# A change to a kernel

A Trainium2 kernel in raw Bass. Each change is traced through the code before it is run; then its result is given, and at the end why.

## The inputs

From the reference program:

~~~python
D_MODEL = 1024
BATCH = 1
SEQ = 1024
DEPTH = 1
CHUNK = 64
NORM_EPS = 1e-6
MIX_WIDTH = D_MODEL
POOL_WIDTH = MIX_WIDTH // 2
POOL_WINDOWS = (2, 4, 8, 16)
POOL_GROUPS = len(POOL_WINDOWS)
POOL_GROUP_DIM = POOL_WIDTH // POOL_GROUPS
GDN_HEAD_DIM = 128
GDN_WIDTH = MIX_WIDTH - POOL_WIDTH
GDN_HEADS = GDN_WIDTH // GDN_HEAD_DIM
CONV_WIDTH = 4
SPLIT_POINTS = (POOL_WIDTH, POOL_WIDTH + GDN_WIDTH, POOL_WIDTH + 2 * GDN_WIDTH, POOL_WIDTH + 3 * GDN_WIDTH, POOL_WIDTH + 4 * GDN_WIDTH, POOL_WIDTH + 4 * GDN_WIDTH + GDN_HEADS)
IN_PROJ_COLS = POOL_WIDTH + 4 * GDN_WIDTH + 2 * GDN_HEADS
PEER_HEADS = 8
PEER_N_KEYS = 128
PEER_N_EXPERTS = PEER_N_KEYS * PEER_N_KEYS
PEER_QUERY_DIM = 256
PEER_HALF = PEER_QUERY_DIM // 2
PEER_TOPK = 16
PEER_TOKEN_BLOCK = 128
kernel_name = "hybrid_pool_gdn_peer_block"
~~~

The reference program's inputs, by name, type and shape:

~~~text
x: float32 [1, 1024, 1024]
norm_mix_gain: float32 [1, 1024]
w_in: float32 [1, 1024, 2568]
conv_w: float32 [1, 4, 1536]
a_log: float32 [1, 4]
dt_bias: float32 [1, 4]
gdn_out_gain: float32 [1, 128]
w_pool: float32 [1, 4, 128, 128]
b_pool: float32 [1, 4, 128]
pool_scale: float32 [1, 512]
w_out: float32 [1, 1024, 1024]
norm_ffn_gain: float32 [1, 1024]
peer_w_query: float32 [1, 1024, 2048]
peer_sub_keys_1: float32 [1, 8, 128, 128]
peer_sub_keys_2: float32 [1, 8, 128, 128]
peer_expert_u: float32 [1, 16384, 1024]
peer_expert_v: float32 [1, 16384, 1024]
norm_final_gain: float32 [1024]
~~~

## The kernel

This version passes the check below. Parts that the changes do not touch are left out, as marked.

~~~python
from contextlib import ExitStack, contextmanager
import numpy as np
import concourse.bass as bass
from concourse import mybir
P = 128
SEQ, DM = 1024, 1024
TILES = SEQ // P
DB = DM // P
CHUNK = 64
HALF = 512
HEADS = 4
HD = 128
POOL_WINDOWS = (2, 4, 8, 16)
PAD = 16
TAPS = 4
EPS = 1e-6
PHEADS, NKEYS, TOPK = 8, 128, 16
QD = 2 * P
PICKS = PHEADS * TOPK
LEVELS = (2, 4, 8, 16, 32)
RING = 8
FRONT = 4
PASS = 2
UNITS = 16
Z_UNIT = UNITS
GROWTH = ([(0, u) for u in (*range(12), Z_UNIT, Z_UNIT + 1, Z_UNIT + 2, Z_UNIT + 3, *range(12, 16))] +
          [(1, u) for u in (*range(12), Z_UNIT, Z_UNIT + 1, *range(12, 16))])
GROWN = len(GROWTH)
PASS_FIRST = [GROWTH.index((0, 0)), GROWTH.index((1, 0)), GROWN]
FIRST_WINDOW = PHEADS - 3
ZW = 2 * P + 4
LOW = -3.0e38
WORK = 9888 - 1024
EXTRA = 3110
DIAGS = 8
class Chain:
    def __init__(self, engine, sem):
        self.engine, self.sem, self.base, self.n = engine, sem, 0, 0
    def mark(self, instruction):
        self.n += 1
        instruction.then_inc(self.sem, 1)
    def settle(self):
        self.engine.wait_ge(self.sem, self.base + self.n)
    def link(self, instruction):
        self.mark(instruction)
        self.settle()
    @contextmanager
    def loop(self, first, end, links):
        base, n = self.base, self.n
        with self.engine.Fori(first, end) as i:
            if links:
                self.base, self.n = i * links + (base + n - first * links), 0
            yield i
            assert self.n - (0 if links else n) == links, f"the body makes {self.n} links"
        self.base, self.n = base, n + (end - first) * links
class Cut:
    def __init__(self, ap):
        self.ap, self.at = ap, 0
    def __call__(self, cols):
        self.at += cols
        assert self.at <= self.ap.shape[1], (self.at, self.ap.shape)
        return self.ap[:, self.at - cols:self.at]
def constants():
    j, i = np.arange(P)[:, None], np.arange(P)[None, :]
    same = (j // CHUNK) == (i // CHUNK)
    level = np.where(j == i, len(LEVELS) + 2, 0)
    for n, s in enumerate((1,) + LEVELS):
        level = level + (n + 1) * ((j // (2 * s) == i // (2 * s)) & (j % (2 * s) < s) & (i % (2 * s) >= s))
    cols = [j == i, np.broadcast_to(np.arange(TOPK), (P, TOPK)), (j % CHUNK) == i[:, :CHUNK], np.ones((P, P)), level, same & (j <= i), same & (j > i)]
    for w in POOL_WINDOWS:
        cols.append(np.broadcast_to(1.0 / np.minimum(np.arange(PAD) + 1, w), (P, PAD)))
    return np.concatenate([c.astype(np.float32) for c in cols], axis=1)
N_KEPT = P + TOPK + CHUNK
N_MARKS = 2 * P
N_MASKS = 2 * P + len(POOL_WINDOWS) * PAD
def build(nc, a, out):
    F32, I32, U32 = mybir.dt.float32, mybir.dt.int32, mybir.dt.uint32
    ALU, ACT, AX = mybir.AluOpType, mybir.ActivationFunctionType, mybir.AxisListType
    PE, V, A, G = nc.tensor, nc.vector, nc.scalar, nc.gpsimd
    ds = bass.ds
    top = ExitStack()
    def sb(name, cols, dtype=F32):
        return top.enter_context(nc.sbuf_tensor(name, [P, cols], dtype))[:, :]
    def sem(name):
        return top.enter_context(nc.semaphore(name))
    def per_head(ap):
        return ap.rearrange("p (h c) -> p h c", h=HEADS)
    def over_heads(ap):
        return ap.unsqueeze(1).to_broadcast([P, HEADS, P])
    def over_cols(ap, cols=P):
        return ap.unsqueeze(2).to_broadcast([ap.shape[0], ap.shape[1], cols])
    with top:
        bank = [top.enter_context(nc.psum_tensor(f"bank{n}", [P, HALF], F32))[:, :] for n in range(8)]
        vc = Chain(V, sem("vector_chain"))
        kept = sb("kept", N_KEPT)
        ident, iota, pair_ident = kept[:, 0:P], kept[:, P:P + TOPK], kept[:, P + TOPK:]
        x_all = sb("x_all", TILES * DM)
        gain_cols = sb("gain_cols", 2 * DB)
        stat = sb("stat", 32)
        eps_col = sb("eps_col", 1)
        late = sb("late", 2 * 8 * DM)
        ring_mem = sb("ring_mem", RING * 2 * DM + EXTRA)
        work = sb("work", WORK)
        w_out = x_all
        w_score = late
        FS, PW = FRONT * P, PASS * P
        qkv_t = late[:, 0:12 * FS]
        z_all = ring_mem[:, 0:TILES * HALF]
        o_all = ring_mem[:, TILES * HALF:2 * TILES * HALF]
        hn_t = ring_mem[:, 2 * TILES * HALF:2 * TILES * HALF + DB * SEQ]
        TH = TILES * HEADS
        lasting = Cut(work)
        marks = lasting(N_MARKS)
        ones, level = marks[:, 0:P], marks[:, P:]
        log_dec, log_sum, beta, beta_dec, dec_end = (lasting(TH) for _ in range(5))
        out_gain = lasting(2)[:, 0:1]
        o_stat = [lasting(8) for _ in range(2)]
        ends = [lasting(4) for _ in range(2)]
        grow = Cut(ring_mem[:, RING * 2 * DM:])
        hn_now = grow(DB * PW)
        raw_now, sum_now, unit_now = (grow(PAD + PW) for _ in range(3))
        w_pool_now, history, small = grow(P), grow(62), grow(56)
        mix = Cut(work[:, lasting.at:])
        masks = mix(2 * P)
        causal, after = masks[:, 0:P], masks[:, P:2 * P]
        inv_count = late[:, 12 * SEQ - 2 * P:12 * SEQ - 2 * P + len(POOL_WINDOWS) * PAD]
        b_pool, pool_scale = small[:, 48:52], small[:, 52:56]
        per_head_in = mix(8)
        a_log, dt_bias = per_head_in[:, 0:4], per_head_in[:, 4:8]
        ab_all = mix(TILES * 8)
        pool_t = o_all[:, 0:4 * FS]
        def kept_history(u):
            if u < 12:
                return history[:, 3 * u:3 * u + 3]
            n = POOL_WINDOWS[u - 12] - 1
            return history[:, 36 + n - (u - 11):36 + n - (u - 11) + n]
        early = Cut(late[:, 0:12 * SEQ])
        wz, gain_mix, hn, junk = early(DB * 2 * ZW), early(DM), early(DM), early(DM)
        hn_tile = [early(DM) for _ in range(4)]
        wc = [late[:, 12 * SEQ + n * DM:12 * SEQ + (n + 1) * DM] for n in range(4)]
        wc_in = [sem(f"wc_in{n}") for n in range(4)]
        x_in = [sem(f"x_in{n}") for n in range(TILES - 2)]
        x_first_in, x_second_in, eps_set, const_in, wz_in, small_in, gains_in = (
            sem(n) for n in ("x_first_in", "x_second_in", "eps_set", "const_in", "wz_in", "small_in", "gains_in"))
        sq_made, ms_made, root_made, rstd_made = (sem(n) for n in ("sumsq_made", "mean_made", "root_made", "rstd_made"))
        hn_made, turned, tile_kept, z_made, z_kept, hn_kept = (
            sem(n) for n in ("hn_made", "hn_turned", "hn_tile_kept", "z_made", "z_kept", "hn_kept"))
        ORDER = (0, 4, 1, 5, 2, 6, 3, 7)
        PAIRS = TILES // 2
        def z_banks(p):
            return bank[(2, 6)[p % 2]], bank[(3, 7)[p % 2]], bank[4 + p % 2]
        with nc.Block() as block:
            @block.sync
            def _(sp):
                sp.dma_start(x_all[:, 0:DM], a["x"][0:P, :]).then_inc(x_first_in, 16)
                sp.dma_start(gain_mix, a["gain_mix"].partition_broadcast(P)).then_inc(const_in, 16)
                sp.dma_start(kept, a["constants"][:, 0:N_KEPT]).then_inc(const_in, 16)
                sp.dma_start(x_all[:, ORDER[1] * DM:(ORDER[1] + 1) * DM], a["x"][ORDER[1] * P:(ORDER[1] + 1) * P, :]).then_inc(x_second_in, 16)
                sp.dma_start(wz, a["wz"]).then_inc(wz_in, 16)
                for t in ORDER[2:]:
                    sp.dma_start(x_all[:, t * DM:(t + 1) * DM], a["x"][t * P:(t + 1) * P, :]).then_inc(x_in[ORDER.index(t) - 2], 16)
                sp.dma_start(marks, a["constants"][:, N_KEPT:N_KEPT + N_MARKS]).then_inc(small_in, 16)
                sp.dma_start(masks, a["constants"][:, N_KEPT + N_MARKS:N_KEPT + N_MARKS + 2 * P]).then_inc(small_in, 16)
                sp.dma_start(inv_count, a["constants"][:, N_KEPT + N_MARKS + 2 * P:]).then_inc(small_in, 16)
                sp.dma_start(small, a["per_channel"]).then_inc(small_in, 16)
                sp.dma_start(per_head_in, a["per_head"].partition_broadcast(P)).then_inc(small_in, 16)
                sp.dma_start(out_gain, a["out_gain"]).then_inc(small_in, 16)
                sp.dma_start(gain_cols, a["gain_cols"]).then_inc(gains_in, 16)
                for s in range(4):
                    sp.dma_start(wc[s], a["wc"][4 + s, :, :]).then_inc(wc_in[s], 16)
            @block.scalar
            def _(act):
                def root_mean(n):
                    if n > 1:
                        act.wait_ge(x_in[n - 2], 16)
                    A.activation(junk, x_all[:, ORDER[n] * DM:(ORDER[n] + 1) * DM], ACT.Square, accum_out=stat[:, n:n + 1]).then_inc(sq_made, 1)
                    act.wait_ge(ms_made, n + 1)
                    A.activation(stat[:, n + 16:n + 17], stat[:, n + 8:n + 9], ACT.Sqrt).then_inc(root_made, 1)
                def keep(n):
                    act.wait_ge(turned, n + 1)
                    if n > 3:
                        act.wait_ge(z_made, (n - 4) // 2 + 1)
                        act.wait_ge(hn_kept, n - 3)
                    A.activation(hn_tile[n % 4][:, 0:HALF], bank[0], ACT.Copy)
                    A.activation(hn_tile[n % 4][:, HALF:DM], bank[1], ACT.Copy).then_inc(tile_kept, 1)
                def keep_z(p):
                    act.wait_ge(z_made, p + 1)
                    first, second, other = z_banks(p)
                    t = ORDER[2 * p]
                    A.activation(z_all[:, t * HALF:t * HALF + 2 * P], first[:, 0:2 * P], ACT.Copy)
                    A.activation(ab_all[:, t * 8:t * 8 + 4], first[:, 2 * P:ZW], ACT.Copy)
                    A.activation(ab_all[:, t * 8 + 4:t * 8 + 8], second[:, 0:4], ACT.Copy)
                    A.activation(z_all[:, t * HALF + 2 * P:(t + 1) * HALF], second[:, 4:ZW], ACT.Copy)
                    t = ORDER[2 * p + 1]
                    if t >= FRONT + PASS:
                        A.activation(z_all[:, t * HALF + 2 * P:(t + 1) * HALF], other[:, 8:8 + 2 * P], ACT.Copy)
                    A.activation(ab_all[:, t * 8:t * 8 + 8], other[:, 0:8], ACT.Copy).then_inc(z_kept, 1)
                act.wait_ge(eps_set, 1)
                A.activation(stat[:, 31:32], eps_col, ACT.Sqrt)
                act.wait_ge(x_first_in, 16)
                root_mean(0)
                act.wait_ge(x_second_in, 16)
                root_mean(1)
                for n in range(TILES):
                    keep(n)
                    if n + 2 < TILES:
                        root_mean(n + 2)
                    if n > 2 and n % 2 == 1:
                        keep_z((n - 3) // 2)
                keep_z(PAIRS - 1)
            @block.vector
            def _(dve):
                def mean(n):
                    dve.wait_ge(sq_made, n + 1)
                    V.tensor_scalar(stat[:, n + 8:n + 9], stat[:, n:n + 1], 1.0 / DM, EPS, ALU.mult, ALU.add).then_inc(ms_made, 1)
                def scale(n):
                    dve.wait_ge(root_made, n + 1)
                    V.reciprocal(stat[:, n + 24:n + 25], stat[:, n + 16:n + 17]).then_inc(rstd_made, 1)
                def norm(n):
                    dve.wait_ge(rstd_made, n + 1)
                    if n > 0:
                        dve.wait_ge(turned, n)
                    V.scalar_tensor_tensor(hn, x_all[:, ORDER[n] * DM:(ORDER[n] + 1) * DM], stat[:, n + 24:n + 25],
                                           gain_mix, ALU.mult, ALU.mult).then_inc(hn_made, 1)
                V.memset(eps_col, EPS).then_inc(eps_set, 1)
                mean(0)
                scale(0)
                dve.wait_ge(const_in, 32)
                norm(0)
                mean(1)
                scale(1)
                for n in range(1, TILES):
                    norm(n)
                    if n + 1 < TILES:
                        mean(n + 1)
                        scale(n + 1)
            @block.tensor
            def _(pe):
                def turn(n):
                    pe.wait_ge(hn_made, n + 1)
                    if n > 0:
                        pe.wait_ge(tile_kept, n)
                    for d in range(DB):
                        m = PE.transpose(bank[d // 4][:, (d % 4) * P:(d % 4 + 1) * P], hn[:, d * P:(d + 1) * P], ident)
                    m.then_inc(turned, 1)
                def project_z(p, half):
                    if half == 0:
                        pe.wait_ge(tile_kept, 2 * p + 2)
                        if p > 1:
                            pe.wait_ge(z_kept, p - 1)
                    first, second, other = z_banks(p)
                    cols = slice(2 * P, 2 * P + 8) if ORDER[2 * p + 1] < FRONT + PASS else slice(2 * P, 2 * ZW)
                    n = cols.stop - cols.start
                    for d in range(half * 4, half * 4 + 4):
                        at = hn_tile[2 * p % 4][:, d * P:(d + 1) * P]
                        w = wz[:, 2 * d * ZW:2 * (d + 1) * ZW]
                        PE.matmul(first[:, 0:ZW], at, w[:, 0:ZW], start=(d == 0), stop=(d == DB - 1))
                        PE.matmul(second[:, 0:ZW], at, w[:, ZW:], start=(d == 0), stop=(d == DB - 1))
                        m = PE.matmul(other[:, 0:n], hn_tile[(2 * p + 1) % 4][:, d * P:(d + 1) * P], w[:, cols], start=(d == 0), stop=(d == DB - 1))
                    if half == 1:
                        m.then_inc(z_made, 1)
                pe.wait_ge(const_in, 32)
                turn(0)
                turn(1)
                turn(2)
                pe.wait_ge(wz_in, 16)
                for p in range(PAIRS):
                    project_z(p, 0)
                    if 2 * p + 3 < TILES:
                        turn(2 * p + 3)
                    project_z(p, 1)
                    if 2 * p + 4 < TILES:
                        turn(2 * p + 4)
            @block.gpsimd
            def _(pool):
                for n in range(TILES):
                    pool.wait_ge(tile_kept, n + 1)
                    G.tensor_copy(hn_t.rearrange("p (d s) -> p d s", d=DB)[:, :, ORDER[n] * P:(ORDER[n] + 1) * P],
                                  hn_tile[n % 4].rearrange("p (d s) -> p d s", d=DB)).then_inc(hn_kept, 1)
        spare, rest = Cut(late[:, 12 * FS:12 * SEQ]), Cut(work[:, lasting.at + mix.at:])
        square = [spare(FS)]
        raw = [spare(PAD + FS) for _ in range(2)]
        root = [spare(FS) for _ in range(2)]
        y = [spare(PAD + FS) for _ in range(2)]
        square.append(spare(FS))
        spare(192)
        diff = [spare(FS) for _ in range(2)]
        w_pool = spare(4 * P)
        front_tile = work[:, lasting.at + DM:lasting.at + DM + HALF]
        SOON = 14
        BEGUN = 4
        sp_a, sp_b, sp_c = (rest(TH) for _ in range(3))
        exp_sum = sp_a
        b_raw = ab_all.rearrange("p (t c) -> p t c", t=TILES)[:, :, 0:HEADS]
        a_raw = ab_all.rearrange("p (t c) -> p t c", t=TILES)[:, :, HEADS:2 * HEADS]
        def by_tile(ap):
            return ap.rearrange("p (t h) -> p t h", t=TILES)
        def over_tiles(ap):
            return ap.unsqueeze(1).to_broadcast([P, TILES, HEADS])
        w_out_in = sem("w_out_in")
        pool_w_in, proj_made, raw_kept, sums_made, silu_made, pooled, pool_kept, pads_made = (
            sem(n) for n in ("pool_w_in", "proj_made", "raw_kept", "sums_made", "silu_made", "pooled", "pool_kept", "pads_made"))
        kept_tiles = nc.dram_tensor("kept_tiles", (3, TILES, 2, P, 2 * P), F32).ap()
        z_tiles = nc.dram_tensor("z_tiles", (TILES, 2, P, 2 * P), F32).ap()
        pool_tiles = nc.dram_tensor("pool_tiles", (TILES, P, HALF), F32).ap()
        hn_tiles = nc.dram_tensor("hn_tiles", ((TILES - FRONT) // PASS, P, DB * PW), F32).ap()
        z_silu, z_stored, pool_stored, qkv_stored, hn_stored = (sem(n) for n in ("z_silu", "z_stored", "pool_stored", "qkv_stored", "hn_stored"))
        square_made, square_sum, norm_root, normed = (sem(n) for n in ("square_made", "square_sum", "norm_root", "qk_normed"))
        soft_in, soft_e, soft_l, dec_made, sums_done, exps_done = (
            sem(n) for n in ("softplus_in", "softplus_exp", "softplus_log", "log_decay_made", "decay_sums_made", "decay_exps_made"))
        with nc.Block() as block:
            @block.sync
            def _(sp):
                sp.dma_start(w_pool, a["w_pool"]).then_inc(pool_w_in, 16)
                for n in range((TILES - FRONT) // PASS):
                    first = FS + n * PW
                    sp.dma_start(hn_tiles[n, :, :].rearrange("p (d s) -> p d s", d=DB),
                                 hn_t.rearrange("p (d s) -> p d s", d=DB)[:, :, first:first + PW]).then_inc(hn_stored, 16)
                def store_kept(u):
                    if u < 8:
                        sp.wait_ge(normed, u + 1)
                    else:
                        sp.wait_ge(silu_made, u + 1)
                    b, h = u % 4 // 2, u % 2
                    sp.dma_start(kept_tiles[u // 4, 1:FRONT, b, :, h * P:(h + 1) * P].rearrange("t p k -> p t k"),
                                 qkv_t[:, u * FS + P:(u + 1) * FS].rearrange("p (t k) -> p t k", t=FRONT - 1)).then_inc(qkv_stored, 16)
                sp.dma_start(w_out, a["w_out"]).then_inc(w_out_in, 16)
                for u in range(4, UNITS):
                    sp.wait_ge(proj_made, u - 3)
                    sp.dma_start(wc[u % 4], a["wc"][(u + 4) % UNITS, :, :]).then_inc(wc_in[u % 4], 16)
                    if u in (8, 9, 10):
                        sp.wait_ge(z_silu, 3)
                        b, tiles = ((0, slice(0, FRONT)), (1, slice(0, FRONT)), (1, slice(FRONT + PASS, TILES)))[u - 8]
                        sp.dma_start(z_tiles[tiles, b, :, :].rearrange("t p k -> p t k"),
                                     z_all.rearrange("p (t k) -> p t k", t=TILES)[:, tiles, b * 2 * P:(b + 1) * 2 * P]).then_inc(z_stored, 16)
                    if u >= 8:
                        store_kept(u - 8)
                for u in range(8, 12):
                    store_kept(u)
                sp.wait_ge(z_stored, 16 * 3)
            @block.tensor
            def _(pe):
                def project(u):
                    pe.wait_ge(wc_in[u % 4], 16 * (u // 4 + 1))
                    if u > 3:
                        pe.wait_ge(raw_kept, u - 3)
                    for d in range(DB):
                        m = PE.matmul(bank[u % 4], wc[u % 4][:, d * P:(d + 1) * P], hn_t[:, d * SEQ:d * SEQ + FS],
                                      start=(d == 0), stop=(d == DB - 1))
                    m.then_inc(proj_made, 1)
                def second(u):
                    if u < 8:
                        pe.wait_ge(square_made, u + 1)
                        if u > 1:
                            pe.wait_ge(norm_root, u - 1)
                        PE.matmul(bank[4 + u % 2], ones, square[u % 2], start=True, stop=True).then_inc(square_sum, 1)
                    elif u >= 12:
                        g = u - 12
                        pe.wait_ge(pool_w_in, 16)
                        pe.wait_ge(sums_made, u + 1)
                        if g > 1:
                            pe.wait_ge(pool_kept, g - 1)
                        PE.matmul(bank[4 + g % 2], w_pool[:, g * P:(g + 1) * P], diff[g % 2], start=True, stop=True).then_inc(pooled, 1)
                project(0)
                project(1)
                pe.wait_ge(small_in, 96)
                pe.wait_ge(dec_made, 1)
                PE.matmul(bank[6][:, 0:TH], causal, log_dec, start=True, stop=True)
                PE.matmul(bank[6][:, TH:2 * TH], after, log_dec, start=True, stop=True).then_inc(sums_done, 1)
                for u in range(2, SOON):
                    project(u)
                    second(u - 2)
                pe.wait_ge(wc_in[SOON % 4], 16 * (SOON // 4 + 1))
                pe.wait_ge(raw_kept, SOON - 3)
                for d in range(BEGUN):
                    m = PE.matmul(bank[SOON % 4], wc[SOON % 4][:, d * P:(d + 1) * P], hn_t[:, d * SEQ:d * SEQ + FS],
                                  start=(d == 0), stop=(d == DB - 1))
                if BEGUN == DB:
                    m.then_inc(proj_made, 1)
                second(SOON - 2)
            @block.scalar
            def _(act):
                def keep_raw(u):
                    act.wait_ge(proj_made, u + 1)
                    if u > 1:
                        act.wait_ge(sums_made, u - 1)
                    old = kept_history(u)
                    A.activation(old, bank[u % 4][:, FS - old.shape[1]:], ACT.Copy)
                    A.activation(raw[u % 2][:, PAD:], bank[u % 4], ACT.Copy).then_inc(raw_kept, 1)
                def silu(u):
                    act.wait_ge(sums_made, u + 1)
                    at = qkv_t[:, u * FS:(u + 1) * FS]
                    A.activation(at, y[u % 2][:, PAD:], ACT.Silu).then_inc(silu_made, 1)
                    if u < 8:
                        act.wait_ge(silu_made, u + 1)
                        if u > 1:
                            act.wait_ge(square_sum, u - 1)
                        A.activation(square[u % 2], at, ACT.Square).then_inc(square_made, 1)
                def norm_sqrt(u):
                    act.wait_ge(square_sum, u + 1)
                    if u > 1:
                        act.wait_ge(normed, u - 1)
                    A.activation(root[u % 2], bank[4 + u % 2], ACT.Sqrt, bias=eps_col).then_inc(norm_root, 1)
                act.wait_ge(small_in, 96)
                A.activation(stat[:, 0:HEADS], a_log, ACT.Exp).then_inc(soft_e, 1)
                A.activation(by_tile(beta), b_raw, ACT.Exp, scale=-1.0).then_inc(soft_e, 1)
                act.wait_ge(soft_in, 1)
                A.activation(sp_b, sp_b, ACT.Exp).then_inc(soft_e, 1)
                act.wait_ge(soft_e, 3)
                A.activation(sp_c, sp_b, ACT.Ln, bias=1.0).then_inc(soft_l, 1)
                act.wait_ge(pads_made, 1)
                keep_raw(0)
                keep_raw(1)
                act.wait_ge(sums_done, 1)
                A.activation(exp_sum, bank[6][:, 0:TH], ACT.Exp)
                A.activation(dec_end, bank[6][:, TH:2 * TH], ACT.Exp).then_inc(exps_done, 1)
                silu(0)
                for u in range(2, SOON):
                    keep_raw(u)
                    if u - 1 < 12:
                        silu(u - 1)
                    if 2 <= u < 4:
                        part = z_all[:, (u - 2) * DM:(u - 1) * DM]
                        A.activation(part, part, ACT.Silu).then_inc(z_silu, 1)
                    if u == 4:
                        part = z_all.rearrange("p (t k) -> p t k", t=TILES)[:, FRONT + PASS:, 2 * P:]
                        A.activation(part, part, ACT.Silu).then_inc(z_silu, 1)
                    if u - 2 < 8:
                        norm_sqrt(u - 2)
            @block.vector
            def _(dve):
                def conv(u):
                    dve.wait_ge(raw_kept, u + 1)
                    if u > 1:
                        dve.wait_ge(silu_made, u - 1)
                    dst = y[u % 2][:, PAD:]
                    taps = [small[:, u * 4 + k:u * 4 + k + 1] for k in range(TAPS)]
                    vc.link(V.tensor_scalar(dst, raw[u % 2][:, PAD:], taps[TAPS - 1], None, ALU.mult))
                    for k in range(1, TAPS):
                        m = V.scalar_tensor_tensor(dst, raw[u % 2][:, PAD - k:PAD + FS - k], taps[TAPS - 1 - k], dst, ALU.mult, ALU.add)
                        if k < TAPS - 1:
                            vc.link(m)
                        else:
                            m.then_inc(sums_made, 1)
                def norm(u):
                    dve.wait_ge(norm_root, u + 1)
                    vc.link(V.reciprocal(root[u % 2], root[u % 2]))
                    at = qkv_t[:, u * FS:(u + 1) * FS]
                    V.tensor_tensor(at, at, root[u % 2], ALU.mult).then_inc(normed, 1)
                def pool_sums(g):
                    u, window = 12 + g, POOL_WINDOWS[g]
                    dve.wait_ge(raw_kept, u + 1)
                    if g == 0:
                        dve.wait_ge(silu_made, 12)
                    src, reach, n = raw[u % 2], 1, 0
                    while reach < window:
                        dst = y[n % 2]
                        vc.link(V.tensor_tensor(dst[:, PAD:], src[:, PAD:], src[:, PAD - reach:PAD + FS - reach], ALU.add))
                        src, reach, n = dst, 2 * reach, n + 1
                    if g > 1:
                        dve.wait_ge(pooled, g - 1)
                    vc.link(V.scalar_tensor_tensor(diff[g % 2], src[:, PAD:], 1.0 / window, raw[u % 2][:, PAD:], ALU.mult, ALU.subtract))
                    vc.link(V.tensor_tensor(diff[g % 2][:, 0:PAD], src[:, PAD:2 * PAD], inv_count[:, g * PAD:(g + 1) * PAD], ALU.mult))
                    V.tensor_tensor(diff[g % 2][:, 0:PAD], diff[g % 2][:, 0:PAD], raw[u % 2][:, PAD:2 * PAD], ALU.subtract).then_inc(sums_made, 1)
                    dve.wait_ge(sums_made, u + 1)
                def pool_out(g):
                    dve.wait_ge(pooled, g + 1)
                    V.tensor_scalar(front_tile[:, g * P:(g + 1) * P], bank[4 + g % 2][:, 0:P],
                                    b_pool[:, g:g + 1], pool_scale[:, g:g + 1], ALU.add, ALU.mult)
                    V.tensor_scalar(pool_t[:, g * FS + P:(g + 1) * FS], bank[4 + g % 2][:, P:],
                                    b_pool[:, g:g + 1], pool_scale[:, g:g + 1], ALU.add, ALU.mult).then_inc(pool_kept, 1)
                dve.wait_ge(small_in, 96)
                vc.link(V.tensor_tensor(by_tile(sp_a), a_raw, over_tiles(dt_bias), ALU.add))
                vc.link(V.tensor_scalar(sp_b, sp_a, -1.0, None, ALU.mult))
                V.tensor_tensor(sp_b, sp_b, sp_a, ALU.min).then_inc(soft_in, 1)
                dve.wait_ge(soft_e, 3)
                vc.link(V.tensor_scalar(beta, beta, 1.0, None, ALU.add))
                vc.link(V.reciprocal(beta, beta))
                dve.wait_ge(soft_l, 1)
                vc.link(V.scalar_tensor_tensor(sp_c, sp_a, 0.0, sp_c, ALU.max, ALU.add))
                V.scalar_tensor_tensor(by_tile(log_dec), by_tile(sp_c), -1.0, over_tiles(stat[:, 0:HEADS]), ALU.mult, ALU.mult).then_inc(dec_made, 1)
                dve.wait_ge(pads_made, 1)
                conv(0)
                dve.wait_ge(exps_done, 1)
                vc.link(V.tensor_copy(log_sum, bank[6][:, 0:TH]))
                vc.link(V.tensor_tensor(beta_dec, beta, exp_sum, ALU.mult))
                conv(1)
                for u in range(2, SOON):
                    if u < 12:
                        conv(u)
                    else:
# ... lines 492 to 496 left out
            def _(pool):
                for buf in (raw[0], raw[1], y[0]):
                    G.memset(buf[:, 0:PAD], 0.0)
                G.memset(y[1][:, 0:PAD], 0.0).then_inc(pads_made, 1)
        mixed_out, x_tile_in = sem("mixed_out"), sem("x_tile_in")
        cut = Cut(work[:, lasting.at:])
# ... lines 503 to 519 left out
        NL, Q_SCALE, W = len(LEVELS), HD ** -0.5, 2 * P
        class Places:
            def __init__(self, take, banks, stats):
                (self.dec, self.row, self.solve, self.scores, self.v_beta, self.k_beta, self.keys, self.q_dec,
                 self.inv_t) = (take(W) for _ in range(9))
                self.half = [b[:, n * W:(n + 1) * W] for b in banks for n in range(2)]
                self.sums, self.means, self.roots, self.rstds = (o_stat[stats][:, 2 * n:2 * n + 2] for n in range(4))
                self.ends = ends[stats]
# ... lines 528 to 536 left out
        def place(u):
            return places[1 if u == 1 else 0]
        def nth(u, i, each):
            return 2 * i + u + 1 if u < 2 else each * u + i + 1
        def pair(ap):
            return ap.rearrange("p (h c) -> p h c", h=2)
        def over_pair(ap):
            return ap.unsqueeze(1).to_broadcast([P, 2, P])
        def raw(u, kind):
            if u < 2:
                return raw_t[:, kind, 2 * u:2 * u + 2, 0:P]
            at = place(u)
            return pair((at.q_dec, at.inv_t, at.keys)[kind])
# ... lines 550 to 553 left out
        D = {n: sem("d_" + n) for n in names}
# ... lines 555 to 557 left out
        X = {n: sem("x_" + n) for n in names}
        names = ("hn_in", "weights_in", "w_pool_in", "projected", "history_read", "raw_kept", "summed", "silu_made", "square_made",
                 "second", "root_made", "done", "stored")
        U = {n: sem("u_" + n) for n in names}
# ... lines 562 to 564 left out
        B = {n: sem("b_" + n) for n in begin_names}
        key_product, w_score_kept, state_zero = sem("key_product"), sem("w_score_kept"), sem("state_zero")
        STEPS = 35
        FIRST_SLOT = (13, 45)
        WEIGHTS = 17 - BEGUN
        HALVES = 4 * PHEADS
        PROJECT = (75, 77, 80, 82)
        RESIDUAL, NEXT_SUM, NEXT_MEAN, NEXT_ROOT, QUERY, TURN, TURNED = 84, 85, 86, 87, 88, 89, 91
        FFN_GAIN, FIN_GAIN = 86, 8
        SCORES = TOPK - 3
        AHEAD = 2
        FRONT_HEADS = AHEAD + 1
        FRONT_HALVES = 4 * FRONT_HEADS
        FIRST_POOL = 26 - BEGUN
        FIRST_GAIN = 31
        LATE_SLOTS = (6, 8, 10, 12)
# ... lines 581 to 584 left out
        def deltas(q, n):
            return [(q - first, 2 * n + b) for b, first in enumerate(FIRST_SLOT) if 0 <= q - first < STEPS]
        def window(w):
            return w + FIRST_WINDOW
        def weights_place(w):
            return h_now if 1 <= window(w) % PHEADS <= 4 else idle_place
        def load_late(w):
            return window(w) % PHEADS == 5 or 12 <= GROWTH[w - 1][1] < Z_UNIT
        def squares(units):
            return sum(u < 8 for _, u in GROWTH[:units])
        def silus(units):
            return sum(u < 12 for _, u in GROWTH[:units])
        def seconds(units):
            return squares(units) + pools(units)
        def pools(units):
            return sum(12 <= u < Z_UNIT for _, u in GROWTH[:units])
        def sums(units):
            return sum(u < Z_UNIT for _, u in GROWTH[:units])
        def growth(w):
            return GROWTH[w] if 0 <= w < GROWN else (None, None)
        def turn_place(u):
            return place(u).half[4]
        def half_weight(n):
            j, s, part = n // 4, n // 2 % 2, n % 2
            return j, s, part, bank[(2, 7)[part] if n < 4 else (3, 7)[part] if n < FRONT_HALVES else 2]
        def query_buffer(n):
            return n if n < 2 * FRONT_HEADS else 2 * FRONT_HEADS + n % 2
        def loads_before(n):
            return 0 if n < 2 * FRONT_HEADS else (n - 2 * FRONT_HEADS) // 2
        def late_half(t, j, k):
            if t == 0 and k in LATE_SLOTS and j + FRONT_HEADS < PHEADS:
                return 4 * (j + FRONT_HEADS) + LATE_SLOTS.index(k)
            return None
        def mixed_bank(t, half):
            return bank[half] if t > 0 else bank[7 - 5 * half]
        with nc.Block() as block:
# ... lines 621 to 639 left out
                def load_x(t):
                    if t > 0:
                        sp.wait_ge(X["h_used"], t)
                        if t > 1:
                            sp.wait_ge(X["f_sumsq"], t - 1)
                        w = t * PHEADS - 4 - FIRST_WINDOW
                        if 0 <= w < GROWN:
                            sp.wait_ge(U["projected"], w + 1)
                    sp.dma_start(h_now, a["x"][t * P:(t + 1) * P, :]).then_inc(x_tile_in, 16)
                def load_pool(t):
                    if t >= FRONT:
                        sp.wait_ge(U["stored"], 16 * PASS_FIRST[(t - FRONT) // PASS + 1])
                    if t > 1:
                        sp.wait_ge(X["out_stored"], 16 * (t - 1))
                    sp.dma_start(hf_tile[t % 2][:, 0:HALF], pool_tiles[t, :, :]).then_inc(X["mixed_in"], 16)
                def store(t):
                    sp.wait_ge(X["out_made"], t + 1)
                    sp.dma_start(out[t * P:(t + 1) * P, :], hf_tile[t % 2]).then_inc(X["out_stored"], 16)
                def load_query(n):
                    at = query_buffer(n)
                    if loads_before(n) > 0:
                        sp.wait_ge(key_product, 2 * (n - 1))
                    sp.dma_start(w_query[at], a["w_query"][n, :, :]).then_inc(w_query_in[at], 16)
                def load_keys(u):
                    sp.wait_ge(D["uw_made"], u)
                    if u // 2 >= FRONT:
                        sp.wait_ge(U["stored"], 16 * (PASS_FIRST[(u // 2 - FRONT) // PASS] + 8))
                    sp.dma_start(place(u).inv_t, kept_tiles[1, u // 2, u % 2, :, :]).then_inc(D["k_in"], 16)
                def load_others(u):
                    sp.wait_ge(D["o_made"], u)
                    if u // 2 >= FRONT:
                        sp.wait_ge(U["stored"], 16 * (PASS_FIRST[(u // 2 - FRONT) // PASS] + 13))
                    sp.dma_start(place(u).q_dec, kept_tiles[0, u // 2, u % 2, :, :]).then_inc(D["qv_in"], 16)
                    sp.dma_start(place(u).keys, kept_tiles[2, u // 2, u % 2, :, :]).then_inc(D["qv_in"], 16)
                def load_z(u):
                    sp.wait_ge(D["ws_made"], nth(u, 1, 2))
                    n = (u // 2 - FRONT) // PASS
                    if n >= 0 and (n, Z_UNIT + u % 2 * 2) in GROWTH:
                        sp.wait_ge(U["stored"], 16 * (GROWTH.index((n, Z_UNIT + u % 2 * 2)) + 2))
                    sp.dma_start(place(u).k_beta, z_tiles[u // 2, u % 2, :, :]).then_inc(D["z_in"], 16)
# ... lines 680 to 729 left out
            def _(act):
# ... lines 731 to 764 left out
                def keep_weights(n):
                    j, s, part, at = half_weight(n)
                    if n == 0:
                        act.wait_ge(D["turned_kv"], 2)
                        act.wait_ge(D["queries_made"], 2)
                        act.wait_ge(qkv_stored, 16 * 12)
                        act.wait_ge(proj_made, UNITS)
                    act.wait_ge(key_product, n + 1)
                    to = w_score.rearrange("p (d k) -> p d k", d=DB)[:, 4 * part:4 * part + 4, j * QD + s * P:j * QD + (s + 1) * P]
                    A.activation(to, at.rearrange("p (d k) -> p d k", d=4), ACT.Copy).then_inc(w_score_kept, 1)
                def keep_pool(u, at):
                    act.wait_ge(proj_made, u + 1)
                    act.wait_ge(sums_made, u - 1)
                    old = kept_history(u)
                    A.activation(old, at[:, FS - old.shape[1]:], ACT.Copy)
                    A.activation(raw_front[u % 2][:, PAD:], at, ACT.Copy).then_inc(raw_kept, 1)
                def turned(t):
                    act.wait_ge(X["hf_turned"], t + 1)
                    A.activation(hf_t[:, 0:HALF], bank[0], ACT.Copy)
                    A.activation(hf_t[:, HALF:DM], bank[1], ACT.Copy).then_inc(X["hf_kept"], 1)
                def gate(n, j):
                    act.wait_ge(X["picked"], n + 1)
                    part = gates[:, ds(j * TOPK, TOPK)]
                    A.activation(part, part, ACT.Exp, accum_out=gate_sum[:, ds(j, 1)]).then_inc(X["gates_made"], 1)
                def cross(t):
                    act.wait_ge(X["used"], t * PICKS + (USED0 + PICKS))
                    for half in range(2):
                        cols = slice(half * HALF, (half + 1) * HALF)
                        A.activation(hf_tile[t % 2][low, cols], low_sum[half][high], ACT.Copy)
                        A.activation(hf_tile[t % 2][high, cols], high_sum[half][low], ACT.Copy).then_inc(X["crossed"], 1)
                def final_sum(t):
                    act.wait_ge(X["straight"], t + 1)
                    act.wait_ge(X["h_used"], min(t + 2, TILES))
                    A.activation(h_now, hf_tile[t % 2], ACT.Square, accum_out=f_stat[:, 0:1]).then_inc(X["f_sumsq"], 1)
                def final_root(t):
                    act.wait_ge(X["f_mean"], t + 1)
                    A.activation(f_stat[:, 2:3], f_stat[:, 1:2], ACT.Sqrt).then_inc(X["f_root"], 1)
                def next_sum(t):
                    act.wait_ge(X["h_made"], t + 1)
                    A.activation(hf_tile[t % 2], h_now, ACT.Square, accum_out=n_stat[:, 0:1]).then_inc(X["n_sumsq"], 1)
                def next_root(t):
                    act.wait_ge(X["n_mean"], t + 1)
                    A.activation(n_stat[:, 2:3], n_stat[:, 1:2], ACT.Sqrt).then_inc(X["n_root"], 1)
                def load_unit(w):
                    if w < GROWN:
                        tile, j = window(w) // PHEADS, window(w) % PHEADS
                        if j == 1:
                            act.wait_ge(X["h_used"], tile + 1)
                            if tile > 0:
                                act.wait_ge(X["f_sumsq"], tile)
                        if j == 5:
                            act.wait_ge(D["gated_turned"], 2 * tile + 4)
                            act.wait_ge(D["state_made"], nth(2 * tile + 3, 1, 2))
                        u = GROWTH[w][1]
                        act.dma_start(weights_place(w), a["wc"][(u + 4) % UNITS if u < Z_UNIT else u, :, :]).then_inc(U["weights_in"], 16)
# ... lines 820 to 880 left out
                def gated_identity(q):
                    j, k = q % PICKS // TOPK, q % TOPK
                    if k == 0:
                        act.wait_ge(X["gates_scaled"], q // TOPK + 1)
                    if q < (TILES - 1) * PICKS:
                        act.wait_ge(X["used"], USED0 + q + 1 - DIAGS)
                        A.activation(diag[k % DIAGS], pair_ident, ACT.Copy, scale=gates[:, ds(j * TOPK + k, 1)]).then_inc(X["weights_made"], 1)
                    else:
                        act.wait_ge(X["used"], USED0 + max(q + 1 - DIAGS // 2, (TILES - 1) * PICKS - DIAGS + 2 * (q % 4) + 2))
                        A.activation(whole_diag[k % (DIAGS // 2)], ident, ACT.Copy, scale=gates[:, ds(j * TOPK + k, 1)]).then_inc(X["weights_made"], 1)
                def pick(t, j, k):
                    n = t * PICKS + j * TOPK + (k + 1)
                    act.wait_ge(X["dot_made"], n)
                    A.activation(scored_gelu[:, k:k + 1], dots[:, k:k + 1], ACT.Gelu).then_inc(X["gelu_made"], 1)
                    act.wait_ge(X["gelu_made"], n)
                    act.wait_ge(X["weights_made"], n)
                    of = diag[k % DIAGS] if t < TILES - 1 else whole_diag[k % (DIAGS // 2)]
                    A.activation(of, of, ACT.Copy, scale=scored_gelu[:, k:k + 1]).then_inc(X["diag_made"], 1)
                    if n + 1 < TILES * PICKS:
                        gated_identity(n + 1)
                for s in range(STEPS):
                    delta(s, 0)
                    delta(s, 1)
                    if s == 8 - BEGUN:
                        keep_pool(14, bank[2])
                    if s == 16 - BEGUN:
                        keep_pool(15, bank[7])
                    if WEIGHTS <= s < WEIGHTS + 4:
# ... lines 909 to 961 left out
            def _(dve):
# ... lines 963 to 1036 left out
                def lower(n, u):
                    at = place(u)
                    V.scalar_tensor_tensor(pair(at.dec), over_pair(level), float(n + 2), pair(at.solve), ALU.is_equal, ALU.mult).then_inc(D["lower_made"], 1)
# ... lines 1040 to 1056 left out
                def pool_out(g, at):
                    dve.wait_ge(pooled, g + 1)
                    V.tensor_scalar(front_tile[:, g * P:(g + 1) * P], at[:, 0:P],
                                    b_pool[:, g:g + 1], pool_scale[:, g:g + 1], ALU.add, ALU.mult)
                    V.tensor_scalar(pool_t[:, g * FS + P:(g + 1) * FS], at[:, P:],
                                    b_pool[:, g:g + 1], pool_scale[:, g:g + 1], ALU.add, ALU.mult).then_inc(pool_kept, 1)
                def residual(t):
                    dve.wait_ge(x_tile_in, t * 16 + 16)
                    dve.wait_ge(mixed_out, t + 1)
                    for half in range(2):
                        h = h_now[:, half * HALF:(half + 1) * HALF]
                        m = V.tensor_tensor(h, mixed_bank(t, half), h, ALU.add)
                    m.then_inc(X["h_made"], 1)
                def next_mean(t):
                    dve.wait_ge(X["n_sumsq"], t + 1)
                    V.tensor_scalar(n_stat[:, 1:2], n_stat[:, 0:1], 1.0 / DM, EPS, ALU.mult, ALU.add).then_inc(X["n_mean"], 1)
                def query(t):
                    dve.wait_ge(X["n_root"], t + 1)
                    vc.link(V.reciprocal(n_stat[:, 3:4], n_stat[:, 2:3]))
                    dve.wait_ge(X["ffn_gain"], t + 1)
                    for half in range(2):
                        cols = slice(half * HALF, (half + 1) * HALF)
                        m = V.scalar_tensor_tensor(hf_tile[t % 2][:, cols], h_now[:, cols], n_stat[:, 3:4], bank[half], ALU.mult, ALU.mult)
                    m.then_inc(X["hf_made"], 1)
# ... lines 1081 to 1137 left out
                def gate(n, j):
                    dve.wait_ge(X["gates_made"], n + 1)
                    vc.link(V.reciprocal(gate_scale[:, ds(j, 1)], gate_sum[:, ds(j, 1)]))
                    part = gates[:, ds(j * TOPK, TOPK)]
                    V.tensor_scalar(part, part, gate_scale[:, ds(j, 1)], None, ALU.mult).then_inc(X["gates_scaled"], 1)
                def take_sum(t):
                    h = hf_tile[t % 2]
                    for half in range(2):
                        cols = slice(half * HALF, (half + 1) * HALF)
                        dve.wait_ge(X["crossed"], 2 * t + half + 1)
                        V.tensor_tensor(h[low, cols], low_sum[half][low], h[low, cols], ALU.add)
                        m = V.tensor_tensor(h[high, cols], high_sum[half][high], h[high, cols], ALU.add)
                    m.then_inc(X["straight"], 1)
                def final_mean(t):
                    dve.wait_ge(X["f_sumsq"], t + 1)
                    V.tensor_scalar(f_stat[:, 1:2], f_stat[:, 0:1], 1.0 / DM, EPS, ALU.mult, ALU.add).then_inc(X["f_mean"], 1)
# ... lines 1154 to 1222 left out
                for s in range(STEPS):
                    delta(s, 0)
                    delta(s, 1)
                    if s == 3:
                        pool_out(1, bank[7])
                    n = s + BEGUN
                    if 9 <= n < 15:
                        pool_step(2, n - 9)
# ... lines 1231 to 1289 left out
            def _(pe):
                def two(to, left, right):
                    for h in range(2):
                        c = slice(h * P, (h + 1) * P)
                        m = PE.matmul(to[:, c], left[:, c], right[:, c], start=True, stop=True)
                    return m
# ... lines 1296 to 1392 left out
                def gain(which):
                    for d in range(DB):
                        m = PE.matmul(bank[d // 4][:, (d % 4) * P:(d % 4 + 1) * P],
                                      gain_cols[:, which * DB + d:which * DB + d + 1].to_broadcast([P, P]), ident, start=True, stop=True)
                    return m
                def ffn_gain(t):
                    pe.wait_ge(X["h_made"], t + 1)
                    gain(0).then_inc(X["ffn_gain"], 1)
                def fin_gain(t):
                    pe.wait_ge(X["hf_kept"], min(t + 2, TILES))
                    if t > 0:
                        pe.wait_ge(X["out_made"], t)
                    gain(1).then_inc(X["fin_gain"], 1)
# ... lines 1406 to 1436 left out
                def turn(t):
                    pe.wait_ge(X["hf_made"], t + 1)
                    for d in range(DB):
                        m = PE.transpose(bank[d // 4][:, (d % 4) * P:(d % 4 + 1) * P], hf_tile[t % 2][:, d * P:(d + 1) * P], ident)
                    m.then_inc(X["hf_turned"], 1)
# ... lines 1442 to 1455 left out
                def pool_unit(u, d, at):
                    if d == 0 or u == 14:
                        pe.wait_ge(wc_in[u % 4], 16 * (u // 4 + 1))
                        pe.wait_ge(raw_kept, u - 1)
                        if u == 15:
                            pe.wait_ge(pool_kept, 2)
                    m = PE.matmul(at, wc[u % 4][:, d * P:(d + 1) * P], hn_t[:, d * SEQ:d * SEQ + FS], start=(d == 0), stop=(d == DB - 1))
                    if d == DB - 1:
                        m.then_inc(proj_made, 1)
                def pool_product(g, at):
                    pe.wait_ge(sums_made, 12 + g + 1)
                    pe.wait_ge(raw_kept, 12 + g + 1)
                    if g == 3:
                        pe.wait_ge(w_score_kept, 4)
                    PE.matmul(at, w_pool[:, g * P:(g + 1) * P], diff[g % 2], start=True, stop=True).then_inc(pooled, 1)
                def first_pool(step):
                    if step == 0:
                        pe.wait_ge(w_out_in, 16)
                        pe.wait_ge(pool_kept, 4)
                        pe.wait_ge(w_score_kept, 4)
                    half, d = step // 4, step % 4
                    PE.matmul(mixed_bank(0, half), hf_tile[0][:, d * P:(d + 1) * P],
                              w_out[:, d * DM + half * HALF:d * DM + (half + 1) * HALF], start=(d == 0), stop=False)
# ... lines 1479 to 1492 left out
                for s in range(STEPS):
                    delta(s, 0)
                    delta(s, 1)
                    if s == 1:
                        pool_product(1, bank[7])
                    if s < 16 - BEGUN:
                        n = s + BEGUN
                        pool_unit(14 + n // 8, n % 8, bank[(2, 7)[n // 8]])
                    if s == 15 - BEGUN:
                        pool_product(2, bank[2])
                    if s == 24 - BEGUN:
                        pool_product(3, bank[2])
                    if WEIGHTS <= s < WEIGHTS + 4:
# ... lines 1506 to 1596 left out
def kernel(x, norm_mix_gain, w_in, conv_w, a_log, dt_bias, gdn_out_gain, w_pool, b_pool, pool_scale, w_out,
# ... lines 1598 to 1605 left out
    ins = {n: nc.dram_tensor("in_" + n, v.shape, mybir.dt.from_np(v.dtype), kind="ExternalInput").ap() for n, v in data.items()}
    out = nc.dram_tensor("out", (SEQ, DM), mybir.dt.float32, kind="ExternalOutput").ap()
# ... lines 1608 to 1613 left out
    def rows(w):
        w = np.asarray(w)
        return w.reshape(-1, P, w.shape[1]).transpose(1, 0, 2).reshape(P, -1)
# ... lines 1617 to 1640 left out
~~~

## The check

Each version is built for the chip and then run in the instruction-level simulator with its race detector on. The run must end, and the outputs must be finite and agree with the reference within bounds. A version can fail by a data race, a semaphore race, a deadlock, NaN or inf, wrong values, a read of memory that it has not written, or a refusal by the build. The simulator fills memory that was never written with NaN and refuses most reads of bytes that still belong to an earlier tile. The race detector takes semaphore waits and drains, with what follows from them, as order. Queue order serves between TensorE's matmuls and transposes, except in the row-tile case below; on another engine it does not order a compute instruction's write after an earlier compute instruction's read, whatever the distance. It also counts as data races, when nothing orders them, two engines on one PSUM bank and 32-partition quadrant, reads included; two matmuls from different row tiles of one tiling mode into one bank and quadrant; and two Pool instructions in which different Q7 cores both read or both write the same 16 partitions, the cores being counted from each operand's start partition. A wait on an engine's compute instruction covers its earlier compute instructions. Most reads of SBUF or PSUM bytes last written under another tensor's name are refused, padding included.

## Change 1, to the kernel above

~~~diff
--- before.py
+++ after.py
@@ -288,7 +288,7 @@
         w_pool = spare(4 * P)
         front_tile = work[:, lasting.at + DM:lasting.at + DM + HALF]
         SOON = 14
-        BEGUN = 4
+        BEGUN = 8
         sp_a, sp_b, sp_c = (rest(TH) for _ in range(3))
         exp_sum = sp_a
         b_raw = ab_all.rearrange("p (t c) -> p t c", t=TILES)[:, :, 0:HEADS]
~~~

### Trace

1. The diff has one hunk: `BEGUN = 4` becomes `BEGUN = 8`. In the second Block it sets how many d-steps of unit 14 go into `bank[2]`, and whether `proj_made` is incremented there. In the last Block it shifts `pool_unit`, `keep_pool`, `pool_product(2)` and `pool_product(3)`, the DVE pool steps, `WEIGHTS = 17 - BEGUN` (13 to 9) and `FIRST_POOL = 26 - BEGUN` (22 to 18). Semaphores touched include `proj_made`, `raw_kept`, `sums_made`, `pooled` and `pool_kept`; banks are 2 and 7.

2. Second Block, PE tail. `for d in range(BEGUN)` runs d = 0..7 into `bank[SOON % 4]` = `bank[2]`, with start at d = 0 and stop at d = 7. The first four sources become eight; `wc[2]` holds DB * P = 1024 columns, so d = 7 ends at 1024, in bounds. The entry waits are `wc_in[2]` >= 64 and `raw_kept` >= 11. Unit 10 used `bank[2]` last and its copy is `raw_kept` = 11, so the bank is free.

3. Is `proj_made` still counted correctly? Units 0..13 give 14. `if BEGUN == DB` now holds (8 == 8), so `m.then_inc(proj_made, 1)` gives 15. The last Block must add only unit 15, for 16. That count closes: `keep_pool(14, bank[2])` waits for 15, and `keep_weights(0)` waits for UNITS = 16.

4. Last Block, PE, trips of `if s < 16 - BEGUN`. The bound is 8 and n = s + 8. At s = 0, n = 8 calls `pool_unit(15, 0, bank[7])`; at s = 4, n = 12 gives d = 4; at s = 7, n = 15 gives d = 7 and the increment to 16. Unit 14 is never issued here, which agrees with step 3. Under the old value unit 15 began at s = 4.

5. Scalar side: `s == 8 - BEGUN` is s = 0, so `keep_pool(14, bank[2])` waits `proj_made` >= 15 and `sums_made` >= 13. Both come from the previous Block's units, so this one proceeds. `s == 16 - BEGUN` is s = 8 for `keep_pool(15, bank[7])`, which follows the PE trip at s = 7.

6. What does `pool_unit(15, 0, bank[7])` wait for? `if d == 0 or u == 14` is true. It waits `wc_in[3]` >= 64, loaded in the second Block; `raw_kept` >= 14, reached by `keep_raw(13)`; and, because of `if u == 15`, `pe.wait_ge(pool_kept, 2)`.

7. Who raises `pool_kept` to 2? Each `pool_out` adds one. `pool_out(1, bank[7])` is printed on DVE at `if s == 3`, and its first line is `dve.wait_ge(pooled, g + 1)`, that is `pooled` >= 2.

8. Who raises `pooled` to 2? In the second Block, `second(u - 2)` for u in 2..13 covers 0..11, and `second(SOON - 2)` covers 12. Only u >= 12 increments `pooled`, so it leaves that Block at 1. The next increment is `pool_product(1, bank[7])`, on PE at `if s == 1`.

9. Could PE reach s = 1 first? The PE stream is in program order: delta(0,0), delta(0,1), then at s = 0 the blocking wait `pool_kept` >= 2, and only afterwards the s = 1 body. The Trainium skill states that each engine has its own instruction stream and program counter, synchronised only through semaphores, so no later PE instruction satisfies an earlier PE wait. The cycle is: PE at s = 0 needs `pool_kept` = 2; DVE at s = 3 needs `pooled` = 2; PE at s = 1 gives it. Under the old value unit 15 began at s = 4, after the product at s = 1, so no cycle existed.

10. Could a left-out line supply the second count? Parts of delta and pool_step are left out. Any `pool_out(1, ...)` still waits `pooled` >= 2, and every printed source of that is behind the PE wait. `pool_product(2, bank[2])` moves to s = 7 and `pool_product(3, bank[2])` to s = 16, also behind it.

11. Remaining shifts, briefly. The DVE's `9 <= n < 15` now covers s = 1..6 for pool_step(2); its body is left out. The weights slots begin at s = 9, after unit 15 ends. Neither is reached before the PE stops. No operand changes shape or memory, so nothing new is illegal for its engine.

12. Weighing: the wait cycle of step 9 holds on every schedule and is met at the first PE trip of the last Block. The bank 2 use and the `proj_made` count close. The forecast is a deadlock.

Verdict before the run: it deadlocks (chance of passing: 3 in 100).

### Result

The version deadlocked.

~~~text
DeadlockException: Deadlock detected!
simulate(): machine quiescent with 45 timeline(s) still parked — deadlock:
  core 0 I-1036: parked on SemWait { wait: SyncWait { sync_type: semaphore, id: 253, ant_name: Some("w_score_kept"), wait_mode: sem_ge_imm, wait_value: Some(12), wait_reg: None }, receive_overhead_ns: 8 }
  core 0 I-14328: parked on SemWait { wait: SyncWait { sync_type: semaphore, id: 166, ant_name: Some("d_turned_kv"), wait_mode: sem_ge_imm, wait_value: Some(1), wait_reg: None }, receive_overhead_ns: 7 }
  core 0 I-21304: parked on SemWait { wait: SyncWait { sync_type: semaphore, id: 135, ant_name: Some("pool_kept"), wait_mode: sem_ge_imm, wait_value: Some(2), wait_reg: None }, receive_overhead_ns: 29 }
[cut]
~~~

## Trying a fix

Steps 6 to 9 of the trace found this fault. I-21304, parked on `pool_kept` with wait value 2, matches the `if u == 15` wait in `pool_unit(15, 0, bank[7])` at s = 0; the list is cut. Product 1 and `pool_out(1, bank[7])` must both come before that wait, without needing later delta steps.

~~~diff
--- before.py
+++ after.py
@@ -1221,9 +1221,8 @@
                 V.memset(dots, 0.0).then_inc(X["used"], USED0)
                 dve.wait_ge(state_zero, 1)
+                pool_out(1, bank[7])
                 for s in range(STEPS):
                     delta(s, 0)
                     delta(s, 1)
-                    if s == 3:
-                        pool_out(1, bank[7])
                     n = s + BEGUN
                     if 9 <= n < 15:
@@ -1491,9 +1490,8 @@
                                       w_score[:, ds(j * QD + d * (PHEADS * QD), QD)], start=(d == 0), stop=(d == DB - 1))
                     m.then_inc(X["scored"], 1)
+                pool_product(1, bank[7])
                 for s in range(STEPS):
                     delta(s, 0)
                     delta(s, 1)
-                    if s == 1:
-                        pool_product(1, bank[7])
                     if s < 16 - BEGUN:
                         n = s + BEGUN
~~~

The product waits for `sums_made` and `raw_kept` of 14, likely both reached in the second Block, and `pool_out` then raises `pool_kept` to 2 without any delta step. The counts and bank 7 order stay whole. The main risk is hidden: `WEIGHTS` is now 9, and `keep_weights(0)` waits for `turned_kv` and `queries_made` of 2, whose delta steps are left out. A second deadlock or a race there is possible. Chance of passing: 62 in 100.

The patched version passed the check.

The pass confirms that product 1 and `pool_out(1, bank[7])`, placed ahead of the loops, end the wait cycle with `BEGUN = 8` kept; the patched version was not run on a chip. It cures the fault. It gives up the slots after delta steps 1 and 3: PE and DVE now pass the waits of these calls before their first delta. The count of 14 in `raw_kept` comes from the printed `keep_raw(13)`; for `sums_made` the forecast's "likely both reached" rested on left-out lines. The pass shows that this count arrives without any DVE delta step, since the DVE now waits in `pool_out(1, bank[7])` before its first delta.

## Why change 1 failed

A wait can be met only by work that does not stand behind it. The overview page of the Trainium skill gives each engine its own instruction stream, synchronised only through semaphores. The same cycle would therefore hang a chip (not run). Before the change, unit 15 began at s = 4, after the product's slot at s = 1 and the DVE's at s = 3.

The trace in hindsight. The forecast was right, and steps 6 to 9 decided it. Two statements rested on left-out lines: step 5's "so this one proceeds", since `delta(s, 0)` and `delta(s, 1)` come first on the scalar engine, and step 11's "Neither is reached before the PE stops", since the DVE's first `pool_step(2, ...)` falls at its own s = 1 and the unseen delta decides whether it gets there. The deadlock needs neither. The patched version passed with every other shift of step 11 in place, so the deadlock hid no second fault that this check finds. Step 10 rightly kept its claim to printed sources.

To carry over. When a constant shifts the slots of an unrolled schedule, recompute for each waiting call the slot of every producer, above all of one that keeps a fixed `s`, here `s == 1` and `s == 3`, and check that no wait depends, directly or through other engines, on a later instruction of its own engine.
